# A change to a kernel

A Trainium2 kernel in raw Bass. Each change is traced through the code before it is run; then its result is given, and at the end why.

## The inputs

From the reference program:

~~~python
D_MODEL = 1024
BATCH = 1
SEQ = 512
DEPTH = 1
SB_HEADS = 8
SB_HEAD_DIM = 64
SB_WIDTH = SB_HEADS * SB_HEAD_DIM
SB_BLOCK = 128
GDN_HEADS = 4
GDN_HEAD_DIM = 128
GDN_WIDTH = GDN_HEADS * GDN_HEAD_DIM
GDN_CONV = 4
GDN_CHUNK = 64
D_MIX = SB_WIDTH + GDN_WIDTH
D_IN = 3 * SB_WIDTH + 4 * GDN_WIDTH + 2 * GDN_HEADS
PEER_HEADS = 8
PEER_NKEYS = 128
PEER_EXPERTS = PEER_NKEYS * PEER_NKEYS
PEER_DKEY = 256
PEER_HALF = PEER_DKEY // 2
PEER_TOPK = 16
PEER_TOKEN_BLOCK = 128
EPS = 1e-6
kernel_name = 'hybrid_stickbreak_gdn_peer'
_drawn_inputs = setup_inputs
def setup_inputs(seed: int = 0) -> dict:
    key = jax.random.key(seed)
    ks = jax.random.split(key, 17)
    f32 = jnp.float32
    L = DEPTH
    def nrm(k, shape, scale):
        return jax.random.normal(k, shape, f32) * scale
    def gain(k, shape):
        return 1.0 + 0.02 * jax.random.normal(k, shape, f32)
    dt = jnp.exp(jax.random.uniform(ks[8], (L, GDN_HEADS), f32, math.log(1e-3), math.log(1e-1)))
    return {
        'x': jax.random.normal(ks[0], (BATCH, SEQ, D_MODEL), f32),
        'norm1_g': gain(ks[1], (L, D_MODEL)),
        'w_in': nrm(ks[2], (L, D_MODEL, D_IN), D_MODEL ** -0.5),
        'sb_q_norm_g': gain(ks[3], (L, SB_HEAD_DIM)),
        'sb_k_norm_g': gain(ks[4], (L, SB_HEAD_DIM)),
        'sb_out_norm_g': gain(ks[5], (L, SB_HEAD_DIM)),
        'gdn_conv_w': nrm(ks[6], (L, GDN_CONV, 3 * GDN_WIDTH), GDN_CONV ** -0.5),
        'gdn_a_log': jnp.log(jax.random.uniform(ks[7], (L, GDN_HEADS), f32, 1.0, 16.0)),
        'gdn_dt_bias': dt + jnp.log(-jnp.expm1(-dt)),
        'gdn_out_norm_g': gain(ks[9], (L, GDN_HEAD_DIM)),
        'w_out': nrm(ks[10], (L, D_MIX, D_MODEL), D_MIX ** -0.5),
        'norm2_g': gain(ks[11], (L, D_MODEL)),
        'peer_w_q': nrm(ks[12], (L, D_MODEL, PEER_HEADS * PEER_DKEY), D_MODEL ** -0.5),
        'peer_keys1': nrm(ks[13], (L, PEER_HEADS, PEER_NKEYS, PEER_HALF), PEER_HALF ** -0.5),
        'peer_keys2': nrm(ks[14], (L, PEER_HEADS, PEER_NKEYS, PEER_HALF), PEER_HALF ** -0.5),
        'peer_u': nrm(ks[15], (L, PEER_EXPERTS, D_MODEL), D_MODEL ** -0.5),
        'peer_v': nrm(ks[16], (L, PEER_EXPERTS, D_MODEL), PEER_TOPK ** -0.5),
    }
def setup_inputs(seed=0):
    import zlib
    import numpy as np
    out = dict(_drawn_inputs(seed))
    spreads = {}
    factors = {'sb_q_norm_g': 5.552,
     'sb_k_norm_g': 6.448,
     'sb_out_norm_g': 3.399,
     'gdn_out_norm_g': 15.256,
     'norm2_g': 13.034}
    for name, (base, spread) in spreads.items():
        noise = np.random.default_rng([zlib.crc32(name.encode()), seed]).standard_normal(out[name].shape)
        drawn = base * np.exp(spread * noise) if base else spread * noise
        out[name] = __import__('jax').numpy.asarray(drawn.astype(out[name].dtype))
    for name, factor in factors.items():
        out[name] = (out[name] * factor).astype(out[name].dtype)
    return out
~~~

## The kernel

This version passes the check below. Parts that the changes do not touch are left out, as marked.

~~~python
import math
from contextlib import ExitStack
import concourse.bass as bass
from concourse import mybir
ALU = mybir.AluOpType
ACT = mybir.ActivationFunctionType
AX = mybir.AxisListType
F32 = mybir.dt.float32
I32 = mybir.dt.int32
U32 = mybir.dt.uint32
P = 128
D = 1024
T = 512
NT = T // P
DC = D // P
SBH, SBD = 8, 64
SBW = SBH * SBD
GH, GD = 4, 128
GW = GH * GD
CONV = 4
EPS = 1e-6
COL_GQ, COL_Z = 3 * SBW, 3 * SBW + 3 * GW
COL_AB = COL_Z + GW
PH, NKEYS, HALF, TOPK = 8, 128, 128, 16
KEY_BITS = 7
NS = 2 * PH
SEL = PH * TOPK
NEG = -1.0e30
LOWEST = -3.0e38
NL = 7
KB = 256
GT = 2
NG = NT // GT
TG = GT * P
BLOCK_COL = {"gq": COL_GQ, "gk": COL_GQ + GW, "gv": COL_GQ + 2 * GW, "z": COL_Z,
             "sq": 0, "sk": SBW, "sv": 2 * SBW}
CHANNELS = ("gq", "gk", "gv")
BY_TOKENS = ("z", "sk", "sq", "sv")
DHALF = DC // 2
BLOCKS = [["gk", "gq", "gv", "z", "sk", "sq", "sv"], ["sk", "sq", "sv", "gk", "gq", "gv", "z"]]
WCOLS = 256
NBLK = 2 * len(BLOCKS[0])
NUNIT = 2 * NBLK
WRING = [3, 2]
AT_ONCE = [4, 2, 1, 1]
def step_heads(t, i):
    n = AT_ONCE[t]
    return [i % 2 + 2 * (hh + n * (i // 2)) for hh in range(n)]
UH = 2
UK = UH * TOPK
NQ = P // UK
LAG = UK + 4
UNITS = NT * PH // UH
ZG, ZW = 36, 32
CHOOSE_AT, CHOOSE_EVERY = SEL - 20, 14
LINKS = 13
def link_places():
    at = {}
    first = {(i, h): (i - 1) * SEL + CHOOSE_AT + CHOOSE_EVERY * h for i in range(1, NT) for h in range(PH)}
    first.update({(0, h): 24 + CHOOSE_EVERY * (h - 3) for h in range(3, PH)})
    first[0, 2] = 9
    for choice, n in first.items():
        for link in range(LINKS):
            at.setdefault(n + link, []).append(choice + (link,))
    for link in range(LINKS):
        at.setdefault(1 + link // 2, []).append((0, 1, link))
    return at
LINK_AT = link_places()
CHOICES = [(0, 0)] + sorted({choice[:2] for links in LINK_AT.values() for choice in links})
SOFT_BEFORE = 8
WEIGH_BEFORE, WEIGH_AFTER = [UK - 4, UK - 3, UK - 2], [1, 2, 3]
PAIRS = 9 * UK
QUAD = 4
QUADS = (NT * SEL - PAIRS) // QUAD
QUAD_ROWS = 9
SINGLE = NT * SEL - QUAD
LATE = NT * SEL - 8
HEAD_SOFT = 6
SOFT = {UK * (k + 1) - SOFT_BEFORE: k for k in range(PAIRS // UK)}
def consumed():
    count, out = 0, {}
    for n in range(NT * SEL + LAG):
        k, j = divmod(n - LAG, UK)
        if 0 <= k < PAIRS // UK and j % NQ == NQ - 1:
            for jj in range(j - NQ + 1, j + 1):
                count += 1
                out["v", k * UK + jj] = count
        q = (n - QUAD_ROWS - PAIRS) // QUAD
        if (n - QUAD_ROWS) % QUAD == 0 and 0 <= q < QUADS:
            for j in range(QUAD):
                count += 1
                out["pair", PAIRS + QUAD * q + j] = count
    return out
CONSUMED = consumed()
PAIR_KB = [130 + 8 * a for a in range(9)] + [48 + 8 * a for a in range(4)] + [16 + 8 * a for a in range(4)] + [203]
def pair_slots():
    free = {}
    for a in range(5):
        free[13 + a] = max(CONSUMED["v", n] for n in range(PAIRS) if n % 10 in (2 * a, 2 * a + 1))
    out, turns = {}, [0] * len(PAIR_KB)
    for n in range(PAIRS, NT * SEL):
        p = n - PAIRS
        slot = p if p < 13 else min(free, key=free.get)
        turns[slot] += 1
        out[n] = slot, turns[slot], free.get(slot, 0)
        free[slot] = CONSUMED["pair", n]
    return out
PAIR_AT = pair_slots()
def spread(main, extra):
    out, j = [], 0
    for i, m in enumerate(main):
        out.append(m)
        want = len(extra) * (i + 1) // len(main)
        out += extra[j:want]
        j = want
    return out
def unit(g, u):
    b, k = divmod(u, 2)
    return BLOCKS[g][b // 2], b % 2, k
def is_rest(g, u):
    name, part, _ = unit(g, u)
    return name in BY_TOKENS and part == 1
def unit_of(g, name, part, k):
    return 4 * BLOCKS[g].index(name) + 2 * part + k
def inverse(t):
    return [("bc", t, 0), ("kk", t, 0)] + [(kind, t, lv) for lv in range(NL) for kind in ("x", "y")]
def recur(t):
    return [("nw", t, 0), ("vn", t, 0), ("os", t, 0), ("st", t, 0), ("on", t, 0)]
def stick(tiles, ahead):
    steps = [(t, i) for t in tiles for i in range(SBH // AT_ONCE[t])]
    out = []
    for k in range(len(steps) + ahead + 1):
        for kind, behind in (("z", 0), ("r", ahead), ("o", ahead + 1), ("sp", 1)):
            if 0 <= k - behind < len(steps):
                out.append((kind,) + steps[k - behind])
    return out
STICKS = [step[1:] for tiles in ([0, 1], [2, 3]) for step in stick(tiles, 2) if step[0] == "z"]
def route(t):
    return [[("h2T", t, 0)], [("h2T", t, 1)], [("q", t, 0)], [("qt", t, 0), ("q", t, 1)], [("s", t, 0), ("qt", t, 1), ("q", t, 2)],
            [("s", t, 1), ("qt", t, 2), ("q", t, 3)], [("s", t, 2), ("qt", t, 3)], [("s", t, 3)]]
ROUTE = [0, 1, 4, 8, 12, 16, 20, 23]
def by_tokens(t, i):
    return t > 0 or i > 1
def first_group():
    after = {0: [("ga", 0, 0)], 1: [("silu", 0, 0), ("ga", 0, 1)], 4: [("silu", 0, 3), ("sqr", 0, 0)],
             5: [("ss", 0, 0), ("silu", 0, 4), ("ga", 0, 2)], 8: [("silu", 0, 7), ("sqr", 0, 1)],
             9: [("ss", 0, 1), ("silu", 0, 8)],
             10: [("silu", 0, 9), ("qk", 0, 0), ("qk", 1, 0)], 13: [("mv", 0, 0)], 14: [("mv", 1, 0), ("mk", 0, 0)],
             15: [("mk", 1, 0)], 18: [("sn", 0, 1)], 19: [("sn", 1, 1)], 20: [("sback", 0, 1)],
             21: [("sback", 1, 1)], 22: [("sn", 0, 0)], 23: [("sn", 1, 0)], 24: [("sback", 0, 0)], 25: [("sback", 1, 0)]}
# ... lines 151 to 171 left out
ON_AT = 2
HELD = {("st", 1, 0): 0, ("on", 1, 0): ON_AT, ("add", 1, 0): 9, ("add", 1, 1): 9, ("n2", 1, 0): 9}
LAST_QUERIES = {26: [("q", 0, 3)], 28: [("qt", 0, 3)], 29: [("s", 0, 3)], 33: [("q", 1, 2)], 34: [("qt", 1, 2)],
# ... lines 175 to 192 left out
SCALE_AT, BEGIN = 32, 40
DELTA = 143
LEVELS = DELTA + 8
RECUR = LEVELS + 4 * NL
MIXED = RECUR + 20
END = MIXED + 14
# ... lines 199 to 231 left out
    kind, t, i = step
# ... lines 233 to 237 left out
    if kind in ("kk", "x", "mk", "nw", "os") or kind == "mix" and t < GT:
        return [a]
    if kind in ("qk", "y", "mv", "vn", "st"):
# ... lines 241 to 247 left out
    if kind in ("q1", "s1"):
# ... lines 249 to 251 left out
    if kind in ("h2T", "q", "qt", "s"):
# ... lines 253 to 255 left out
    if kind in ("mix", "wo") or kind == "sback" and t >= GT:
        return [2 + turn % 2]
    if kind in ("ht", "rb", "proj", "ss", "sback") or kind == "ga" and i != 1:
        return [turn % 4 if t == 0 or kind == "sback" else 2 + turn % 2]
    return []
def layer_kernel(nc, x, norm1_g, w_in, w_ab, sb_q_norm_g, sb_k_norm_g, sb_out_norm_g, gdn_conv_w, gdn_a_log,
# ... lines 262 to 267 left out
    BEFORE, AT = first_group(), places()
    ORDER = BEFORE + [step for n in sorted(AT) for step in AT[n]]
# ... lines 270 to 278 left out
    BEFORE_USES = {b: max(n for step, (bb, n) in USE.items() if bb == b) for b in range(8)}
    UNITS_DONE = [step for step in ORDER if step[0] == "proj" and unit(step[1], step[2])[0] in CHANNELS]
    NORMED = [step for step in ORDER if step[0] == "sn"]
    HALVED = [step[1:] for step in ORDER if step[0] == "proj" and unit(*step[1:])[0] in BY_TOKENS and unit(*step[1:])[1:] == (0, 1)]
    with ExitStack() as ctx:
        def sb(name, shape, dt=F32):
            return ctx.enter_context(nc.sbuf_tensor(name, shape, dt))
        def sem(name):
            return ctx.enter_context(nc.semaphore(name))
        arena = sb("arena", [P, 211 * KB])
        def at(kb, *shape):
            n = math.prod(shape)
            o = int(kb * KB)
            v = arena[:, o:o + n]
            if len(shape) == 2:
                v = v.rearrange("p (a b) -> p a b", a=shape[0])
            elif len(shape) == 3:
                v = v.rearrange("p (a b c) -> p a b c", a=shape[0], b=shape[1])
            return v
        xs = at(0, NT, D)
        S = at(189, GH, P)
# ... lines 300 to 330 left out
        def of_tiles(i0, i1, i2, i3):
            return [at(k, GH, P) for k in (i0, i1, i2, i3)]
# ... lines 333 to 341 left out
        w_q_h = [[at(k + 4 * c, NS * HALF // 2) for c in range(DC)] for k in (16, 138)]
        w_q_s = [at(138 + 8 * c, NS * HALF) for c in range(DC)]
        keysT = at(130, NS, NKEYS)
        UB, VB = 8, 10
# ... lines 346 to 348 left out
        FIRST = 10
        first_row = [at(k, D) for k in (8, 12, 80, 84, 174, 122, 126, 170, 178, 182)]
        EARLY, EARLY_AT = 8, 29
        zrows = [at(80, UK * ZG), at(84.5, UK * ZG)]
        eid = [at(89 + 0.5 * i, SEL).bitcast(U32) for i in range(2)]
        gates = [at(90 + 0.5 * i, SEL) for i in range(2)]
        dots, gel, wt = (at(91 + 0.5 * i, SEL) for i in range(3))
# ... lines 356 to 359 left out
        best, esum, erec = (at(94.5 + i * 0.0625, TOPK) for i in (0, 3, 4))
# ... lines 361 to 368 left out
        diag_w = [at(106 + 2 * i, QUAD, P) for i in range(2)]
        quad_w = [at(94.8125 + 0.0625 * i, QUAD) for i in range(2)]
        qs = [at(110, NS, P), at(122, NS, P)]
        h2T = [at(k, DC, P) for k in (118, 182, 118, 118)]
        iota = sb("iota", [P, TOPK], U32)
        ident = sb("ident", [P, P])
# ... lines 375 to 391 left out
        psum = ctx.enter_context(nc.psum_tensor("psum", [P, 8, 512], F32))
# ... lines 393 to 404 left out
        s = {n: sem(n) for n in (
            "ident_rdy", "consts", "g1_in", "par_in", "wab_in", "wout_in", "wo_part", "wq_in", "keys_in", "g2_in",
            "halved", "xss_rdy", "eps_rdy", "x0_rdy", "root_rdy", "diag_rdy", "conv_done", "silu_done", "gsq_rdy", "rs_rdy", "gate_dve", "gate_act",
            "sq_rdy", "snorm", "qd_rdy", "decT_add", "dec_rdy", "s_rdy", "on_rdy", "osq_rdy", "osum_rdy", "oroot_rdy", "nsum_rdy", "nroot_rdy", "osn_rdy",
            "l_rdy", "sp_rdy", "r_ps",
            "h2_half", "h2p_rdy", "e_out", "u_free", "v_free",
            "eight", "linked", "weighed", "gel_rdy", "z_clear", "e_head", "recip", "gel4", "scaled", "spread", "last_spread", "y_half", "y_out", "late_added", "last_out", "stored")}
        def filled(kind, t, i=0, slot=0):
            b, n = USE[kind, t, i, slot]
            return bank_full[b], n
        def read(kind, t, i=0, slot=0):
            b, n = USE[kind, t, i, slot]
            return bank_read[b], n
        def bank_for(kind, t, i=0, slot=0):
            return bank[USE[kind, t, i, slot][0]]
        def heads(v):
            return v.rearrange("p (h i) -> p h i", h=GH)
        def half_of(v, lv, second):
            return v.rearrange("p (n two z) -> p n two z", two=2, z=1 << lv)[:, :, second]
        def halves_of(v, lv, second):
            return v.rearrange("p h (n two z) -> p (h n) two z", two=2, z=1 << lv)[:, :, second]
        def linked(t, h, link):
            return s["linked"], CHOICES.index((t, h)) * LINKS + link + 1
        def turned(g, dc):
            return read("ht", g, dc if g else dc // 2)
        def of(g):
            return slice(g * GT, (g + 1) * GT)
        def u_place(n):
            if n >= PAIRS:
                slot, turn_, _ = PAIR_AT[n]
                return pair_row[slot][:, 0:D], pair_in[slot], turn_
            if n < FIRST:
                return first_row[n], first_in[n], 1
            return u_row[(n - FIRST) % UB], u_in[(n - FIRST) % UB], (n - FIRST) // UB + 1
        def v_place(n):
            return v_row[n % VB], v_in[n % VB], n // VB + 1, CONSUMED["v", n - VB] if n >= VB else 0
        def unit_rows(j):
            group, place = j % NQ, j // NQ
            return group, place, group * (UK // NQ) + place
# ... lines 444 to 452 left out
        def _(sp):
            def w_block(g, b):
                block_ = BLOCK_COL[BLOCKS[g][b // 2]] // WCOLS + b % 2
                slot = b % WRING[g]
                if b >= WRING[g]:
                    last = 2 * (b - WRING[g]) + 1
                    if unit(g, last)[0] in BY_TOKENS and not is_rest(g, last):
                        sp.wait_ge(s["halved"], HALVED.index((g, last)) + 1)
                    else:
                        sp.wait_ge(*filled("proj", g, last))
                sp.dma_start(wbuf[g][slot], w_in[block_]).then_inc(w_block_in[g][slot], 16)
# ... lines 464 to 531 left out
            def tri(dst, src, op, base, cm, step, fill):
                return pool.affine_select(out=dst, in_=src, compare_op=op, fill=fill, base=base,
                                          pattern=[[step, P]], channel_multiplier=cm)
# ... lines 535 to 595 left out
            def gather_v(k, j):
                n = k * UK + j
                at_ = unit_rows(j)[2]
                if j == 0:
                    pool.wait_ge(*linked(k * UH // PH, k * UH % PH + UH - 1, 12))
                row, landed, _, free = v_place(n)
                if free > 0:
                    pool.wait_ge(s["v_free"], free)
                pool.indirect_dma_start(row, None, v_d,
                                        bass.IndirectOffsetOnAxis(ap=eidT[k % (2 * PH // UH)][:, at_:at_ + 1], axis=0)
                                        ).then_inc(landed, 16)
# ... lines 607 to 644 left out
        def _(pe):
            def claim(kind, t, i=0, slot=0):
                b, n = USE[kind, t, i, slot]
                if n > 1:
                    pe.wait_ge(bank_read[b], n - 1)
                return bank[b]
# ... lines 651 to 830 left out
            def step_(kind, t, i):
# ... lines 832 to 904 left out
                elif kind == "h2T":
                    ps = claim("h2T", t, i)
                    pe.wait_ge(s["h2_half"], 2 * t + i + 1)
                    for c in range(4):
                        mm = pe.transpose(ps[:, c * P:(c + 1) * P], h2[t][:, (4 * i + c) * P:(4 * i + c + 1) * P], ident[:])
                    mm.then_inc(filled("h2T", t, i)[0], 1)
                elif kind == "q":
                    ps = claim("q", t, i)
                    if i == 0:
                        for a in range(2):
                            pe.wait_ge(*read("h2T", t, a))
                    if i % 2 == 0:
                        pe.wait_ge(s["wq_in"], 16 * DC * (3 if t >= GT else 1 + i // 2))
# ... lines 918 to 928 left out
                elif kind == "q1":
                    ps = claim("q1", 0, i)
                    if i == 0:
                        for a in range(2):
                            pe.wait_ge(*read("h2T", 0, a))
                        pe.wait_ge(s["wq_in"], 16 * DC)
                    for j in range(2 * i, 2 * i + 2):
                        for c in range(DC):
                            mm = pe.matmul(ps[:, j * P:(j + 1) * P], w_q_h[0][c][:, j * HALF:(j + 1) * HALF], h2T[0][:, c],
                                           start=c == 0, stop=c == DC - 1)
                    mm.then_inc(filled("q1", 0, i)[0], 1)
                elif kind == "s1":
                    ps = claim("s1", 0, i)
                    pe.wait_ge(*read("q1", 0, i))
                    pe.wait_ge(s["keys_in"], 16)
                    for j in range(2 * i, 2 * i + 2):
                        mm = pe.matmul(ps[:, j * NKEYS:(j + 1) * NKEYS], qs[0][:, j], keysT[:, j], start=True, stop=True)
                    mm.then_inc(filled("s1", 0, i)[0], 1)
                elif kind == "qt":
                    ps = claim("qt", t, i)
                    pe.wait_ge(*read("q", t, i))
                    for j in range(4):
                        mm = pe.transpose(ps[:, j * P:(j + 1) * P], qs[t % 2][:, 4 * i + j], ident[:])
# ... lines 952 to 961 left out
            def load_y(i):
                if 0 < i < NT - 1:
                    pe.wait_ge(s["y_out"], 2 * i)
                else:
                    for b in y_bank[i]:
                        pe.wait_ge(bank_read[b], BEFORE_USES[b])
                for half in range(2):
                    pe.wait_ge(*read("wo", i, half))
                    pe.matmul(bank[y_bank[i][half]], ident[:] if i == NT - 1 else swap, xs[:, i, half * 512:(half + 1) * 512], start=True,
                              stop=False, skip_group_check=True)
            def rows(k, j):
                if j == 0:
                    pe.wait_ge(s["weighed"], 6 * (k + 1))
                last = k % (SEL // UK) == SEL // UK - 1 and j + NQ == UK
                for half, jj in [(half, jj) for half in range(2) for jj in range(j, j + NQ)]:
# ... lines 977 to 985 left out
                                   start=False, stop=last, skip_group_check=True)
                    if half:
                        mm.then_inc(s["v_free"], 1)
                    elif last and jj == j + NQ - 1:
                        mm.then_inc(s["y_half"], 1)
            def quad_rows(q):
                if q < QUADS - 1:
                    pe.wait_ge(s["spread"], q + 1)
                for j in range(QUAD):
                    n = PAIRS + QUAD * q + j
                    if q == QUADS - 1:
                        pe.wait_ge(s["last_spread"], j + 1)
                    i, c = divmod(n, SEL)
                    if n >= SINGLE:
                        pe.wait_ge(last_in[n - SINGLE], 16)
                    row = pair_row[PAIR_AT[n][0]]
                    for half in range(2 if n < LATE else 1):
                        mm = pe.matmul(bank[y_bank[i][half]], diag_w[q % 2][:, j], row[:, D + half * 512:D + (half + 1) * 512],
                                       start=False, stop=c == SEL - 1 or half == 1 and n == LATE - 1, skip_group_check=True)
                        if half == 0 and c == SEL - 1 and n < LATE:
                            mm.then_inc(s["y_half"], 1)
                    mm.then_inc(s["v_free"], 1)
            pe.wait_ge(s["ident_rdy"], 1)
            for step in BEFORE:
                step_(*step)
            for n in range(NT * SEL + LAG):
# ... lines 1012 to 1025 left out
        def _(act):
            def gate_steps(g, i):
                tiles = of(g)
                if i == 1:
                    act.wait_ge(s["par_in"], 16 * len(pars))
                    act.preload_act_table_set("natural_log_exp_and_others")
                    if g == 0:
# ... lines 1033 to 1065 left out
            def silu(g, u):
                name, part, k = unit(g, u)
                n = UNITS_DONE.index(("proj", g, u))
                act.wait_ge(s["conv_done"], n + 1)
                dst = {"gk": gkT, "gq": gqT, "gv": gvT}[name][g][:, 2 * part + k]
                act.activation(dst, conv[g][n % 2], ACT.Silu).then_inc(s["silu_done"], 1)
# ... lines 1072 to 1098 left out
            def step_(kind, t, i):
# ... lines 1100 to 1154 left out
                elif kind == "bc":
                    act.wait_ge(*filled("bc", t))
                    if t == 3:
                        for i in range(SBH // AT_ONCE[3]):
                            act.wait_ge(*filled("o", 3, i))
                    act.activation(qdT[t], heads(bank_for("bc", t)), ACT.Exp).then_inc(s["qd_rdy"], 1)
                    act.wait_ge(*read("bc", t))
                    for h in range(GH):
# ... lines 1163 to 1178 left out
                elif kind in ("nw", "vn"):
                    act.wait_ge(*filled(kind, t))
                    act.copy((nwT if kind == "nw" else nv)[t], heads(bank_for(kind, t))).then_inc(read(kind, t)[0], 1)
                elif kind == "os":
                    act.wait_ge(*filled("os", t))
                    if t == 3:
                        act.wait_ge(s["on_rdy"], 3)
                    act.activation(og_sq[t], bank_for("os", t), ACT.Square)
                    act.copy(og[g][:, t % GT], bank_for("os", t)).then_inc(read("os", t)[0], 1)
                elif kind == "osn":
                    act.drain()
                    act.activation(osb_sq[t], osb[g] if t >= GT else osb[g][:, t], ACT.Square).then_inc(s["osq_rdy"], 1)
                    if t < GT:
                        act.wait_ge(s["osum_rdy"], t + 1)
                        act.activation(oroot, st[:, 1, 0:GH + SBH], ACT.Ln)
                        act.drain()
                        act.activation(oroot, oroot, ACT.Exp, scale=-0.5).then_inc(s["oroot_rdy"], 1)
                elif kind == "n2" and t < GT:
                    act.wait_ge(s["nsum_rdy"], t + 1)
                    act.activation(nroot, st[:, 1, 0:1], ACT.Ln)
                    act.drain()
                    act.activation(nroot, nroot, ACT.Exp, scale=-0.5).then_inc(s["nroot_rdy"], 1)
                elif kind == "mix":
                    act.wait_ge(*filled("mix", t, i))
# ... lines 1203 to 1207 left out
                elif kind == "h2T":
                    act.wait_ge(*filled("h2T", t, i))
                    if t == 1 and i == 0:
                        act.wait_ge(s["u_free"], FIRST)
                    elif t and i == 0:
                        act.wait_ge(*filled("q", t - 1, 3))
                    act.copy(h2T[t][:, 4 * i:4 * i + 4], heads(bank_for("h2T", t, i))).then_inc(read("h2T", t, i)[0], 1)
                elif kind == "q":
                    act.wait_ge(*filled("q", t, i))
                    if t >= 2:
                        act.wait_ge(*linked(t - 2, PH - 1, 3))
                    elif t == 1 and i == 0:
                        act.wait_ge(s["u_free"], 7)
                    act.copy(qs[t % 2][:, 4 * i:4 * i + 4], heads(bank_for("q", t, i))).then_inc(read("q", t, i)[0], 1)
                elif kind in ("q1", "s1"):
                    act.wait_ge(*filled(kind, 0, i))
                    two = slice(2 * i, 2 * i + 2)
                    act.copy(qs[0][:, two], heads(bank_for(kind, 0, i))[:, two]).then_inc(read(kind, 0, i)[0], 1)
                    if kind == "s1" and i == 0:
                        load_h2(0)
                elif kind == "qt":
                    act.wait_ge(*filled("qt", t, i))
                    act.copy(qs[t % 2][:, 4 * i:4 * i + 4], heads(bank_for("qt", t, i))).then_inc(read("qt", t, i)[0], 1)
                elif kind == "s":
                    act.wait_ge(*filled("s", t, i))
                    act.copy(qs[t % 2][:, 4 * i:4 * i + 4], heads(bank_for("s", t, i))).then_inc(read("s", t, i)[0], 1)
            def soft(k):
                v = gates[k * UK // SEL % 2][:, k * UK % SEL:k * UK % SEL + UK]
                act.wait_ge(*linked(k * UH // PH, k * UH % PH + UH - 1, 7))
                act.activation(v, v, ACT.Exp).then_inc(s["e_out"], 1)
            def finish(i):
                for half in range(2):
                    if half:
                        act.wait_ge(s["v_free"], SEL * (i + 1))
                    else:
                        act.wait_ge(s["y_half"], i + 1)
                    act.copy(xs[:, i, half * 512:(half + 1) * 512], bank[y_bank[i][half]]).then_inc(s["y_out"], 1)
            def load_h2(i):
                act.wait_ge(s["h2_half"], 2 * i + 2)
                if 0 < i < NT - 1:
                    act.wait_ge(s["u_free"], i * SEL)
                else:
                    for b in (4, 5) if i == 0 else (0, 1):
                        act.wait_ge(bank_read[b], BEFORE_USES[b])
                for half in range(2):
                    ins = act.copy(h2p[i][:, half * 512:(half + 1) * 512], h2[i][:, half * 512:(half + 1) * 512])
                ins.then_inc(s["h2p_rdy"], 1)
            def gelu(k):
                c = slice(k % (SEL // UK) * UK, (k % (SEL // UK) + 1) * UK)
                act.wait_ge(s["u_free"], (k + 1) * UK)
                act.activation(gel[:, c], dots[:, c], ACT.Gelu).then_inc(s["gel_rdy"], 1)
            def soft_head(hp):
                i, c = divmod(PAIRS + TOPK * hp, SEL)
                v = gates[i % 2][:, c:c + TOPK]
                act.preload_act_table_set("natural_log_exp_and_others")
                act.wait_ge(*linked(i, c // TOPK, 7))
                act.activation(v, v, ACT.Exp, accum_out=esum[:, 4 + hp % 4:5 + hp % 4]).then_inc(s["e_head"], 1)
                act.preload_act_table_set("gelu_and_others")
            def gelu_quad(q):
                n = PAIRS + QUAD * q
                c = n % SEL
                act.wait_ge(s["u_free"], n + QUAD)
                act.activation(gel[:, c:c + QUAD], dots[:, c:c + QUAD], ACT.Gelu).then_inc(s["gel4"], 1)
            def spread_quad(q):
                act.wait_ge(s["scaled"], q + 1)
                if q >= 2:
                    act.wait_ge(s["v_free"], CONSUMED["pair", PAIRS + QUAD * (q - 1) - 1])
                which = ident[:] if PAIRS + QUAD * q >= (NT - 1) * SEL else swap
                for j in range(QUAD):
                    ins = act.activation(diag_w[q % 2][:, j], which, ACT.Copy, scale=quad_w[q % 2][:, j:j + 1])
                    if q == QUADS - 1:
                        ins.then_inc(s["last_spread"], 1)
                if q < QUADS - 1:
                    ins.then_inc(s["spread"], 1)
            for step in BEFORE:
                step_(*step)
            for n in range(NT * SEL + 1):
                i, c = divmod(n, SEL)
                if i and c == 0 and i < NT - 1:
                    load_h2(i)
                if n and n % UK == 0 and n <= PAIRS:
                    gelu(n // UK - 1)
                    if n < PAIRS:
                        act.preload_act_table_set("natural_log_exp_and_others")
                if n > PAIRS and (n - PAIRS) % QUAD == 0:
                    gelu_quad((n - PAIRS) // QUAD - 1)
                if n > PAIRS + QUAD and (n - PAIRS) % QUAD == 2:
                    spread_quad((n - PAIRS) // QUAD - 1)
                if n == PAIRS + 10:
                    load_h2(NT - 1)
                if i in (1, 2) and c == LAG:
                    finish(i - 1)
                if n == (NT - 1) * SEL + QUAD_ROWS + 2:
                    finish(NT - 2)
                if (n + HEAD_SOFT) % TOPK == 0 and PAIRS <= n + HEAD_SOFT < NT * SEL:
                    soft_head((n + HEAD_SOFT - PAIRS) // TOPK)
                if n in SOFT:
                    soft(SOFT[n])
                for step in AT.get(n, []):
                    step_(*step)
            spread_quad(QUADS - 1)
            act.wait_ge(s["v_free"], NT * SEL)
            act.copy(xs[:, NT - 1, 0:512], bank[y_bank[NT - 1][0]]).then_inc(s["y_out"], 1)
            act.wait_ge(s["last_out"], 1)
            act.dma_start(out_d[:, NT - 1, 512:1024], xs[:, NT - 1, 512:1024]).then_inc(s["stored"], 16)
        @block.vector
        def _(dve):
# ... lines 1315 to 1330 left out
            def newton(dst, root, w):
                t = st[:, 2, 0:dst.shape[-1]]
                dve.scalar_tensor_tensor(t, root, -0.5, w, ALU.mult, ALU.mult)
                dve.drain()
                dve.tensor_tensor(t, t, root, ALU.mult)
                dve.drain()
                dve.scalar_tensor_tensor(dst, t, 1.5, root, ALU.add, ALU.mult)
                dve.drain()
# ... lines 1339 to 1359 left out
            def conv_unit(g, u):
# ... lines 1361 to 1363 left out
                if n == 0:
                    dve.wait_ge(s["consts"], 1)
                    dve.wait_ge(s["par_in"], 16 * len(pars))
                r, c, w = raw[g][n % 2], conv[g][n % 2], cwc[:, ch]
                dve.wait_ge(*read("proj", g, u))
# ... lines 1369 to 1588 left out
            def step_(kind, t, i):
                g = t // GT
                if kind == "xsc":
                    scale_x(t)
                elif kind == "ht" and t == 0:
                    if i == 0:
                        dve.wait_ge(s["g1_in"], 16)
                        dve.wait_ge(*filled("rb", 0))
                        dve.tensor_copy(conv[0][1], bank_for("rb", 0)[:, 0:TG]).then_inc(read("rb", 0)[0], 1)
                        dve.drain()
                    dve.wait_ge(*filled("ht", 0, i))
                    for c in range(2):
                        ins = dve.scalar_tensor_tensor(hT[0][:, 2 * i + c], bank_for("ht", 0, i)[:, c * TG:(c + 1) * TG], g1c[:, 2 * i + c:2 * i + c + 1],
                                                       conv[0][1], ALU.mult, ALU.mult)
                    ins.then_inc(read("ht", 0, i)[0], 1)
                elif kind == "proj" and unit(t, i)[0] in CHANNELS:
                    conv_unit(t, i)
                elif kind == "ga":
                    gate_steps(t, i)
                elif kind == "ss":
                    lengths(t, i)
                elif kind == "sn":
                    dve.wait_ge(s["sq_rdy"], NORMED.index(("sn", t, i)) + 1)
                    v, sq = stage["sk" if i else "sq"][g], squares[g]
                    if g == 0:
                        v, sq = v[:, t], sq[:, t]
                    norm_heads(v, sq, 1.0 if i else SBD ** -0.5).then_inc(s["snorm"], 1)
                elif kind == "sp":
                    attention(t, i)
                elif kind == "osn" and t >= GT:
                    dve.wait_ge(s["osq_rdy"], t + 1)
                    norm_heads(osb[g] if t >= GT else osb[g][:, t], osb_sq[t], 1.0).then_inc(s["osn_rdy"], 1)
                elif kind == "add":
                    dve.wait_ge(*filled("wo", t, i))
                    xv = xs[:, t, i * 512:(i + 1) * 512]
                    dve.tensor_tensor(xv, xv, bank_for("wo", t, i), ALU.add).then_inc(read("wo", t, i)[0], 1)
                    if t < GT:
                        square_half(t, i)
                elif kind == "n2":
                    norm2(t)
                elif kind == "choose":
                    choose_first(i)
                elif kind in ("bc", "kk", "qk", "x", "y", "st", "on"):
                    delta(kind, t, i)
# ... lines 1633 to 1719 left out
            def choose_rest(scores, pair_, pair_rest, first):
# ... lines 1721 to 1751 left out
                dve.scalar_tensor_tensor(eid[0][:, last], ids[:, 0:8], float(NKEYS), ids[:, 8:16], ALU.mult, ALU.add
                                         ).then_inc(s["linked"], LINKS)
            def weigh(k, link):
                c = slice(k * UK % SEL, k * UK % SEL + UK)
                v = gates[k * UK // SEL % 2][:, c].rearrange("p (h k) -> p h k", h=UH)
                if link == 0:
                    dve.wait_ge(s["e_out"], k + 1)
                else:
                    dve.wait_ge(s["weighed"], 6 * k + link)
                if link == 0:
                    ins = dve.tensor_reduce(esum[:, 0:UH], v, AX.X, ALU.add)
                elif link == 1:
                    ins = dve.reciprocal(erec[:, 0:UH], esum[:, 0:UH])
                elif link == 2:
                    ins = dve.tensor_tensor(v, v, erec[:, 0:UH].unsqueeze(2).to_broadcast([P, UH, TOPK]), ALU.mult)
                elif link == 3:
                    dve.wait_ge(s["gel_rdy"], k + 1)
                    ins = dve.tensor_tensor(wt[:, c].rearrange("p (h k) -> p h k", h=UH), gel[:, c].rearrange("p (h k) -> p h k", h=UH), v,
                                            ALU.mult)
                elif link == 4:
                    ins = dve.transpose(wT, wt[:, c])
                else:
                    if k >= 2:
                        dve.wait_ge(s["v_free"], (k - 1) * UK)
                    else:
                        dve.wait_ge(s["z_clear"], 1)
                    ins = dve.tensor_tensor(zrows[k % 2].rearrange("p (g x) -> p g x", x=ZG)[:, :, 0:NQ].rearrange("p (a b) x -> p a b x", a=NQ),
                                            wT.rearrange("p (a b) -> p a b", a=NQ).unsqueeze(3).to_broadcast([P, NQ, UK // NQ, NQ]),
                                            quarter.unsqueeze(1).unsqueeze(1).to_broadcast([P, NQ, UK // NQ, NQ]), ALU.mult)
                ins.then_inc(s["weighed"], 1)
            def weigh_head(hp):
                dve.wait_ge(s["e_head"], hp + 1)
                dve.reciprocal(erec[:, 4 + hp % 4:5 + hp % 4], esum[:, 4 + hp % 4:5 + hp % 4]).then_inc(s["recip"], 1)
            def scale_quad(q):
                n = PAIRS + QUAD * q
                i, c = divmod(n, SEL)
                hp = (n - PAIRS) // TOPK
                dve.wait_ge(s["gel4"], q + 1)
                dve.wait_ge(s["recip"], hp + 1)
                if q >= 2:
                    dve.wait_ge(s["spread"], q - 1)
                dve.scalar_tensor_tensor(quad_w[q % 2], gel[:, c:c + QUAD], erec[:, 4 + hp % 4:5 + hp % 4], gates[i % 2][:, c:c + QUAD],
                                         ALU.mult, ALU.mult).then_inc(s["scaled"], 1)
            def add_late(n):
                q, j = divmod(n - PAIRS, QUAD)
                row, w = pair_row[PAIR_AT[n][0]][:, D + 512:2 * D], quad_w[q % 2][:, j:j + 1]
                dve.wait_ge(s["scaled"], q + 1)
                if n >= SINGLE:
                    dve.wait_ge(last_in[n - SINGLE], 16)
                if n == LATE:
                    ins = dve.tensor_scalar(late_sum, row, w, None, ALU.mult)
                else:
                    dve.wait_ge(s["late_added"], n - LATE)
                    ins = dve.scalar_tensor_tensor(late_sum, row, w, late_sum, ALU.mult, ALU.add)
                ins.then_inc(s["late_added"], 1)
            dve.memset(S, 0.0).then_inc(s["s_rdy"], 1)
            for step in BEFORE:
                if step not in HELD:
                    step_(*step)
            dve.wait_ge(s["h2p_rdy"], 1)
            for n in range(NT * SEL):
                i, c = divmod(n, SEL)
                if i and c == 0:
                    dve.wait_ge(s["h2p_rdy"], i + 1)
                row, landed, times = u_place(n)
                dve.wait_ge(landed, 16 * times)
                dve.tensor_tensor_reduce(row, row, h2p[i], 1.0, 0.0, ALU.mult, ALU.add, dots[:, c:c + 1]).then_inc(s["u_free"], 1)
                for step in HELD:
                    if HELD[step] == n:
                        step_(*step)
                for step in AT.get(n, []):
                    step_(*step)
                for link in LINK_AT.get(n, []):
                    choose(*link)
                if UK <= n < PAIRS + UK and c % UK in WEIGH_AFTER:
                    weigh(n // UK - 1, WEIGH_AFTER.index(c % UK) + 3)
                if n < PAIRS and c % UK in WEIGH_BEFORE:
                    weigh(n // UK, WEIGH_BEFORE.index(c % UK))
                if n >= PAIRS and c % TOPK == 0:
                    weigh_head((n - PAIRS) // TOPK)
                if n > PAIRS + QUAD and (n - PAIRS) % QUAD == (0 if n >= SINGLE else 1):
                    scale_quad((n - PAIRS) // QUAD - 1)
            for n in range(LATE, SINGLE):
                add_late(n)
                if n == LATE:
                    scale_quad(QUADS - 1)
            for n in range(SINGLE, NT * SEL):
                add_late(n)
            dve.wait_ge(s["v_free"], CONSUMED["pair", LATE - 1])
            dve.wait_ge(s["late_added"], NT * SEL - LATE)
            dve.tensor_tensor(xs[:, NT - 1, 512:1024], bank[y_bank[NT - 1][1]], late_sum, ALU.add).then_inc(s["last_out"], 1)
_OUTS = ((1, T, D), "float32")
def kernel(**inputs):
    import numpy as _np
    import concourse.bacc as _bacc
    from concourse import mybir as _mybir
    from concourse.bass_utils import run_bass_kernel_spmd as _run
    a = {k: _np.asarray(v) for k, v in inputs.items()}
    w = a["w_in"][0].reshape(DC, P, -1).transpose(1, 0, 2)
    blocks = w[:, :, :COL_AB].reshape(P, DC, COL_AB // WCOLS, WCOLS).transpose(2, 0, 1, 3).copy()
    for name in BY_TOKENS:
        c = BLOCK_COL[name]
        for half in range(2):
            blocks[c // WCOLS + half] = w[:, half * DHALF:(half + 1) * DHALF, c:c + 2 * WCOLS].reshape(P, DC, WCOLS)
    a["w_in"] = blocks
    a["w_ab"] = w[:, :, COL_AB:]
    a["norm1_g"] = a["norm1_g"][0].reshape(DC, P).T
    a["gdn_conv_w"] = a["gdn_conv_w"][0].reshape(CONV, 3 * GH, P).transpose(2, 1, 0)
    keys = _np.stack([a.pop("peer_keys1")[0], a.pop("peer_keys2")[0]], 1)
    a["peer_uv"] = _np.concatenate([a["peer_u"][0], a["peer_v"][0]], 1)
    a["keys_t"] = keys.reshape(1, NS, NKEYS, HALF).transpose(0, 1, 3, 2)
    nc = _bacc.Bacc("TRN2", target_bir_lowering=False, num_devices=1, dynamic_dma_scratch_size=8192)
    arrays, args = {}, []
    for name in ("x", "norm1_g", "w_in", "w_ab", "sb_q_norm_g", "sb_k_norm_g", "sb_out_norm_g", "gdn_conv_w", "gdn_a_log",
                 "gdn_dt_bias", "gdn_out_norm_g", "w_out", "norm2_g", "peer_w_q", "keys_t", "peer_u", "peer_v", "peer_uv"):
        v = _np.ascontiguousarray(a[name])
        arrays[f"in_{name}"] = v
        args.append(nc.dram_tensor(f"in_{name}", v.shape, _mybir.dt.from_np(v.dtype), kind="ExternalInput").ap())
    out = nc.dram_tensor("out_0", _OUTS[0], _mybir.dt.from_np(_np.dtype(_OUTS[1])), kind="ExternalOutput").ap()
    layer_kernel(nc, *args, out)
    r = _run(nc, [arrays], core_ids=[0])
    return r.results[0]["out_0"]
~~~

## The check

Each version is built for the chip and then run in the instruction-level simulator with its race detector on. The run must end, and the outputs must be finite and agree with the reference within bounds. A version can fail by a data race, a semaphore race, a deadlock, NaN or inf, wrong values, a read of memory that it has not written, or a refusal by the build. The simulator fills memory that was never written with NaN and refuses most reads of bytes that still belong to an earlier tile.

## Change 1, to the kernel above

~~~diff
--- before.py
+++ after.py
@@ -74,7 +74,8 @@
 QUADS = (NT * SEL - PAIRS) // QUAD
 QUAD_ROWS = 9
 SINGLE = NT * SEL - QUAD
-LATE = NT * SEL - 8
+ALONE = NT * SEL - 2 * QUAD
+LATE = [ALONE, ALONE + 1] + list(range(SINGLE, NT * SEL))
 HEAD_SOFT = 6
 SOFT = {UK * (k + 1) - SOFT_BEFORE: k for k in range(PAIRS // UK)}
 def consumed():
@@ -408,7 +409,7 @@
             "sq_rdy", "snorm", "qd_rdy", "decT_add", "dec_rdy", "s_rdy", "on_rdy", "osq_rdy", "osum_rdy", "oroot_rdy", "nsum_rdy", "nroot_rdy", "osn_rdy",
             "l_rdy", "sp_rdy", "r_ps",
             "h2_half", "h2p_rdy", "e_out", "u_free", "v_free",
-            "eight", "linked", "weighed", "gel_rdy", "z_clear", "e_head", "recip", "gel4", "scaled", "spread", "last_spread", "y_half", "y_out", "late_added", "last_out", "stored")}
+            "eight", "linked", "weighed", "gel_rdy", "z_clear", "e_head", "recip", "gel4", "scaled", "spread", "gel1", "row_scaled", "row_spread", "y_half", "y_out", "late_added", "last_out", "stored")}
         def filled(kind, t, i=0, slot=0):
             b, n = USE[kind, t, i, slot]
             return bank_full[b], n
@@ -934,7 +935,7 @@
                         pe.wait_ge(s["wq_in"], 16 * DC)
                     for j in range(2 * i, 2 * i + 2):
                         for c in range(DC):
-                            mm = pe.matmul(ps[:, j * P:(j + 1) * P], w_q_h[0][c][:, j * HALF:(j + 1) * HALF], h2T[0][:, c],
+                            mm = pe.matmul(ps[:, j % 4 * P:(j % 4 + 1) * P], w_q_h[0][c][:, j * HALF:(j + 1) * HALF], h2T[0][:, c],
                                            start=c == 0, stop=c == DC - 1)
                     mm.then_inc(filled("q1", 0, i)[0], 1)
                 elif kind == "s1":
@@ -942,7 +943,7 @@
                     pe.wait_ge(*read("q1", 0, i))
                     pe.wait_ge(s["keys_in"], 16)
                     for j in range(2 * i, 2 * i + 2):
-                        mm = pe.matmul(ps[:, j * NKEYS:(j + 1) * NKEYS], qs[0][:, j], keysT[:, j], start=True, stop=True)
+                        mm = pe.matmul(ps[:, j % 4 * NKEYS:(j % 4 + 1) * NKEYS], qs[0][:, j], keysT[:, j], start=True, stop=True)
                     mm.then_inc(filled("s1", 0, i)[0], 1)
                 elif kind == "qt":
                     ps = claim("qt", t, i)
@@ -989,20 +990,20 @@
                     elif last and jj == j + NQ - 1:
                         mm.then_inc(s["y_half"], 1)
             def quad_rows(q):
-                if q < QUADS - 1:
+                if q < QUADS - 2:
                     pe.wait_ge(s["spread"], q + 1)
                 for j in range(QUAD):
                     n = PAIRS + QUAD * q + j
-                    if q == QUADS - 1:
-                        pe.wait_ge(s["last_spread"], j + 1)
+                    if n >= ALONE:
+                        pe.wait_ge(s["row_spread"], n - ALONE + 1)
                     i, c = divmod(n, SEL)
                     if n >= SINGLE:
                         pe.wait_ge(last_in[n - SINGLE], 16)
                     row = pair_row[PAIR_AT[n][0]]
-                    for half in range(2 if n < LATE else 1):
+                    for half in range(1 if n in LATE else 2):
                         mm = pe.matmul(bank[y_bank[i][half]], diag_w[q % 2][:, j], row[:, D + half * 512:D + (half + 1) * 512],
-                                       start=False, stop=c == SEL - 1 or half == 1 and n == LATE - 1, skip_group_check=True)
-                        if half == 0 and c == SEL - 1 and n < LATE:
+                                       start=False, stop=c == SEL - 1 or half == 1 and n == SINGLE - 1, skip_group_check=True)
+                        if half == 0 and c == SEL - 1 and n < ALONE:
                             mm.then_inc(s["y_half"], 1)
                     mm.then_inc(s["v_free"], 1)
             pe.wait_ge(s["ident_rdy"], 1)
@@ -1221,8 +1222,8 @@
                     act.copy(qs[t % 2][:, 4 * i:4 * i + 4], heads(bank_for("q", t, i))).then_inc(read("q", t, i)[0], 1)
                 elif kind in ("q1", "s1"):
                     act.wait_ge(*filled(kind, 0, i))
-                    two = slice(2 * i, 2 * i + 2)
-                    act.copy(qs[0][:, two], heads(bank_for(kind, 0, i))[:, two]).then_inc(read(kind, 0, i)[0], 1)
+                    two = slice(2 * i % 4, 2 * i % 4 + 2)
+                    act.copy(qs[0][:, 2 * i:2 * i + 2], heads(bank_for(kind, 0, i))[:, two]).then_inc(read(kind, 0, i)[0], 1)
                     if kind == "s1" and i == 0:
                         load_h2(0)
                 elif kind == "qt":
@@ -1275,10 +1276,16 @@
                 which = ident[:] if PAIRS + QUAD * q >= (NT - 1) * SEL else swap
                 for j in range(QUAD):
                     ins = act.activation(diag_w[q % 2][:, j], which, ACT.Copy, scale=quad_w[q % 2][:, j:j + 1])
-                    if q == QUADS - 1:
-                        ins.then_inc(s["last_spread"], 1)
-                if q < QUADS - 1:
-                    ins.then_inc(s["spread"], 1)
+                ins.then_inc(s["spread"], 1)
+            def row_alone(n):
+                q, j = divmod(n - PAIRS, QUAD)
+                c = n % SEL
+                act.wait_ge(s["u_free"], n + 1)
+                act.activation(gel[:, c:c + 1], dots[:, c:c + 1], ACT.Gelu).then_inc(s["gel1"], 1)
+                if j == 0:
+                    act.wait_ge(s["v_free"], CONSUMED["pair", PAIRS + QUAD * (q - 1) - 1])
+                act.wait_ge(s["row_scaled"], n - ALONE + 1)
+                act.activation(diag_w[q % 2][:, j], ident[:], ACT.Copy, scale=quad_w[q % 2][:, j:j + 1]).then_inc(s["row_spread"], 1)
             for step in BEFORE:
                 step_(*step)
             for n in range(NT * SEL + 1):
@@ -1289,10 +1296,14 @@
                     gelu(n // UK - 1)
                     if n < PAIRS:
                         act.preload_act_table_set("natural_log_exp_and_others")
-                if n > PAIRS and (n - PAIRS) % QUAD == 0:
+                if PAIRS < n <= ALONE and (n - PAIRS) % QUAD == 0:
                     gelu_quad((n - PAIRS) // QUAD - 1)
-                if n > PAIRS + QUAD and (n - PAIRS) % QUAD == 2:
+                if PAIRS + QUAD < n < ALONE and (n - PAIRS) % QUAD == 2:
                     spread_quad((n - PAIRS) // QUAD - 1)
+                if n == ALONE:
+                    spread_quad(QUADS - 3)
+                if n > ALONE:
+                    row_alone(n - 1)
                 if n == PAIRS + 10:
                     load_h2(NT - 1)
                 if i in (1, 2) and c == LAG:
@@ -1305,7 +1316,6 @@
                     soft(SOFT[n])
                 for step in AT.get(n, []):
                     step_(*step)
-            spread_quad(QUADS - 1)
             act.wait_ge(s["v_free"], NT * SEL)
             act.copy(xs[:, NT - 1, 0:512], bank[y_bank[NT - 1][0]]).then_inc(s["y_out"], 1)
             act.wait_ge(s["last_out"], 1)
@@ -1792,16 +1802,25 @@
                     dve.wait_ge(s["spread"], q - 1)
                 dve.scalar_tensor_tensor(quad_w[q % 2], gel[:, c:c + QUAD], erec[:, 4 + hp % 4:5 + hp % 4], gates[i % 2][:, c:c + QUAD],
                                          ALU.mult, ALU.mult).then_inc(s["scaled"], 1)
+            def scale_row(n):
+                q, j = divmod(n - PAIRS, QUAD)
+                c = n % SEL
+                dve.wait_ge(s["gel1"], n - ALONE + 1)
+                if j == 0:
+                    dve.wait_ge(s["spread"], q - 1)
+                hp = (n - PAIRS) // TOPK
+                dve.scalar_tensor_tensor(quad_w[q % 2][:, j:j + 1], gel[:, c:c + 1], erec[:, 4 + hp % 4:5 + hp % 4], gates[1][:, c:c + 1],
+                                         ALU.mult, ALU.mult).then_inc(s["row_scaled"], 1)
             def add_late(n):
                 q, j = divmod(n - PAIRS, QUAD)
                 row, w = pair_row[PAIR_AT[n][0]][:, D + 512:2 * D], quad_w[q % 2][:, j:j + 1]
-                dve.wait_ge(s["scaled"], q + 1)
+                dve.wait_ge(s["row_scaled"], n - ALONE + 1)
                 if n >= SINGLE:
                     dve.wait_ge(last_in[n - SINGLE], 16)
-                if n == LATE:
+                if n == LATE[0]:
                     ins = dve.tensor_scalar(late_sum, row, w, None, ALU.mult)
                 else:
-                    dve.wait_ge(s["late_added"], n - LATE)
+                    dve.wait_ge(s["late_added"], LATE.index(n))
                     ins = dve.scalar_tensor_tensor(late_sum, row, w, late_sum, ALU.mult, ALU.add)
                 ins.then_inc(s["late_added"], 1)
             dve.memset(S, 0.0).then_inc(s["s_rdy"], 1)
@@ -1814,6 +1833,12 @@
                 if i and c == 0:
                     dve.wait_ge(s["h2p_rdy"], i + 1)
                 row, landed, times = u_place(n)
+                if n == ALONE:
+                    scale_quad(QUADS - 3)
+                elif ALONE < n < SINGLE:
+                    scale_row(n - 1)
+                    if n > ALONE + 1:
+                        add_late(n - 2)
                 dve.wait_ge(landed, 16 * times)
                 dve.tensor_tensor_reduce(row, row, h2p[i], 1.0, 0.0, ALU.mult, ALU.add, dots[:, c:c + 1]).then_inc(s["u_free"], 1)
                 for step in HELD:
@@ -1829,16 +1854,15 @@
                     weigh(n // UK, WEIGH_BEFORE.index(c % UK))
                 if n >= PAIRS and c % TOPK == 0:
                     weigh_head((n - PAIRS) // TOPK)
-                if n > PAIRS + QUAD and (n - PAIRS) % QUAD == (0 if n >= SINGLE else 1):
+                if PAIRS < n < ALONE and (n - PAIRS) % QUAD == 0:
                     scale_quad((n - PAIRS) // QUAD - 1)
-            for n in range(LATE, SINGLE):
+                if n >= SINGLE:
+                    scale_row(n - 1)
+            scale_row(NT * SEL - 1)
+            for n in LATE[2:]:
                 add_late(n)
-                if n == LATE:
-                    scale_quad(QUADS - 1)
-            for n in range(SINGLE, NT * SEL):
-                add_late(n)
-            dve.wait_ge(s["v_free"], CONSUMED["pair", LATE - 1])
-            dve.wait_ge(s["late_added"], NT * SEL - LATE)
+            dve.wait_ge(s["v_free"], CONSUMED["pair", SINGLE - 1])
+            dve.wait_ge(s["late_added"], len(LATE))
             dve.tensor_tensor(xs[:, NT - 1, 512:1024], bank[y_bank[NT - 1][1]], late_sum, ALU.add).then_inc(s["last_out"], 1)
 _OUTS = ((1, T, D), "float32")
 def kernel(**inputs):
~~~

### Trace

1. Hunks in order.
 - Constants: `LATE` becomes a list; `ALONE` is new.
 - Semaphores: `last_spread` goes; `gel1`, `row_scaled`, `row_spread` come.
 - PE `q1`/`s1` and ACT `q1`/`s1`: PSUM columns are taken modulo 4.
 - PE `quad_rows`: wait per row from `ALONE` on; which rows skip half 1.
 - ACT: `spread_quad` always increments `spread`; `row_alone` is new; loop conditions change; the trailing `spread_quad(QUADS - 1)` goes.
 - DVE: `scale_row` is new, `add_late` waits differ, loop conditions and tail change. Buffers: `gel`, `quad_w`, `diag_w`, `late_sum`.

2. Numbers. NT*SEL = 512, PAIRS = 9*32 = 288, QUADS = 224/4 = 56, SINGLE = 508, ALONE = 504. LATE = [504, 505, 508, 509, 510, 511]. Rows 504..507 are quad 54 (`q % 2` = 0); rows 508..511 are quad 55 (`q % 2` = 1).

3. `q1`/`s1`. For i = 0 the columns are j = 0, 1; for i = 1 they are 2, 3; `j % 4` leaves both alone. On ACT, `2 * i % 4` parses as (2i)%4, giving 0 and 2, while `qs[0][:, 2 * i:2 * i + 2]` keeps the same destination. A larger i would now fold into one 512-column bank, with reader and writer folded alike. Same values either way.

4. Is every quad and row processed exactly once on ACT? `gelu_quad` runs for n = 292..504, giving quads 0..53. `spread_quad` runs for n = 294..502, giving (214//4)-1 = 52 at the end; n == 504 adds `spread_quad(QUADS - 3)` = 53, after `gelu_quad(53)` in the same trip. `row_alone(n - 1)` runs for n = 505..512, rows 504..511, since the range is `NT * SEL + 1`. Complete.

5. The same on DVE. `PAIRS < n < ALONE` gives n = 292..500, quads 0..52; quad 53 is scaled at the head of n = 504. `scale_row` runs at n = 505, 506, 507 for 504, 505, 506; n = 508..511 after the reduce for 507..510; then `scale_row(NT * SEL - 1)`. Eight rows in ascending order, so `row_scaled >= n - ALONE + 1` names the right increment. `add_late(n - 2)` runs at 506 and 507 for 504 and 505, and the tail takes 508..511. Six adds, matching `len(LATE)`.

6. `scale_quad` moved one trip earlier, from remainder 1 to 0: can it wait on something DVE has yet to do? At n = 292 quad 0 needs `gel4 >= 1`, hence `u_free >= 292`, which the reduce of row 291 supplies. `recip >= 1` comes from `weigh_head(0)` at n = 288. At n = 300 quad 2 needs `spread >= 1`, from ACT n = 294, which asks `scaled >= 1`, issued by DVE at 292. At n = 372 quad 20 needs `spread >= 19`, from ACT n = 366. `soft_head(6)` at ACT n = 378 waits for link 7 of the choice begun at DVE n = 364, hence DVE n = 371; that precedes nothing circular. No cycle here.

7. Is there a cycle in the ending? At DVE 504 `scale_quad(53)` needs `gel4 >= 54`, which ACT gives after `u_free >= 504`, from row 503. ACT `spread_quad(53)` then needs `scaled >= 54` and `v_free` up to row 495, quad 51, which PE runs on `spread >= 52`. DVE 505 needs `gel1 >= 1`: `row_alone(504)` issues the gelu ahead of its other waits, on `u_free >= 505` from the reduce at 504. DVE 506 needs `gel1 >= 2`, so `row_alone(504)` must finish: its `v_free` target is row 499 (quad 52, needing `spread >= 53`) and `row_scaled >= 1`, issued at DVE 505. `scale_row(507)` at 508 needs `u_free >= 508`, from row 507; `scale_row(508)` at 509 comes after reduce 508. `row_alone(508)` needs row 503 consumed, which needs `spread >= 54`, issued at ACT 504. Everything resolves.

8. WAR on `quad_w`. `scale_row(504)` writes `quad_w[0][:, 0]`; its previous reader is `spread_quad(52)`, and `dve.wait_ge(s["spread"], q - 1)` asks 53, the 53rd increment being quad 52. `scale_row(508)` asks 54, quad 53, the last reader of `quad_w[1]`. Later columns follow on the same engine after that wait, and no writer touches them again.

9. WAR on `diag_w`. Slot 0 was last read by quad 52; `CONSUMED["pair", PAIRS + QUAD * 53 - 1]` is row 499, its last row. Slot 1 for quad 55 awaits row 503. PE waits `row_spread >= n - 503`, one increment per row in ACT order. The removed `last_spread` had its only printed wait replaced by this, and quads below 54 still have `spread`, which receives 54 increments.

10. Do the scalars and reads on DVE have completion waits? `erec` slot 4 + 13%4 serves rows 496..511; DVE waited `recip >= 14` in `scale_quad(52)`. The Trainium skill's Vector page warns that program order alone does not make a same-engine read-after-write safe; `add_late` reads `quad_w` after `row_scaled >= n - ALONE + 1`, and reads `late_sum` after `late_added >= LATE.index(n)` (1 for 505, 2 for 508, 5 for 511). `gel` columns go through `gel1`. `gates[1]` agrees with i = 3, 3%2 = 1.

11. Has the V half of rows 504 and 505 landed when DVE reads it? DVE waited `landed` for those rows before their reduces, on `pair_in`. Rows 508..511 wait for `last_in`, as PE does. `gather_pair` is left out. Rows 504..507 on PE reach `row_spread` through `row_scaled`, `gel1` and `u_free`, which follow that landing.

12. Half 1 of the last tile. PE skips rows 504, 505, 508..511 for half 1 and runs 506 and 507, stopping at n == 507. DVE adds exactly the six skipped rows. The final add waits `v_free >= CONSUMED["pair", 507]`, and rows after 507 write only half 0. Per the skill's PSUM page collisions are per bank and quadrant; `y_bank[i][half]` separates the halves. `y_half` for tile 2 comes at n = 383 < 504, and row 511 is excluded as earlier.

13. Could `late_sum` hold live bytes at n = 506? Formerly its first write came after all reduces; now reduces 506..511 remain, which read `h2p[3]` and U rows. Its address is left out, so this stays unsettled and gives no fault on the printed lines. The printed references to `LATE` all suit the list. Two extra semaphores are small against the 256 on the core, of which some are reserved.

14. Weighing. No count, column or wait fails. The riskiest new access is `scale_row` overwriting `quad_w` column by column while ACT still spreads; `dve.wait_ge(s["spread"], q - 1)` closes it. What remains is the unseen placement of `late_sum`. The forecast is a pass.

Verdict before the run: it passes the check (chance of passing: 83 in 100).

### Result

The version passed the check. It also gave the right result on a Trainium2 chip.

## Why change 1 passed

A near version deadlocked:

~~~text
DeadlockException: Deadlock detected!
simulate(): machine quiescent with 49 timeline(s) still parked — deadlock:
  core 0 I-11491: parked on SemWait { wait: SyncWait { sync_type: semaphore, id: 225, ant_name: Some("gel4"), wait_mode: sem_ge_imm, wait_value: Some(2), wait_reg: None }, receive_overhead_ns: 11 }
  core 0 I-204: parked on SemWait { wait: SyncWait { sync_type: semaphore, id: 232, ant_name: Some("y_out"), wait_mode: sem_ge_imm, wait_value: Some(5), wait_reg: None }, receive_overhead_ns: 0 }
[cut]
~~~

From that version to this one:

~~~diff
--- before.py
+++ after.py
@@ -1855,5 +1855,5 @@
                 if n >= PAIRS and c % TOPK == 0:
                     weigh_head((n - PAIRS) // TOPK)
-                if PAIRS + QUAD < n < ALONE and (n - PAIRS) % QUAD == 0:
+                if PAIRS < n < ALONE and (n - PAIRS) % QUAD == 0:
                     scale_quad((n - PAIRS) // QUAD - 1)
                 if n >= SINGLE:
~~~

The place easiest to break is the first trip of the moved scaling. On DVE, `if PAIRS < n < ALONE and (n - PAIRS) % QUAD == 0:` first holds at n = 292, which gives `scale_quad(0)`. Its `scaled` increment is the one that ACT's `spread_quad(0)`, at n = 294, waits for with `act.wait_ge(s["scaled"], q + 1)`.

The near version had `PAIRS + QUAD < n`. PAIRS + QUAD is 292, so the strict bound drops n = 292; the first trip is n = 296 and calls `scale_quad(1)`. Quad 0 is never scaled and `scaled` stays 0. ACT stops at n = 294, before `gelu_quad(1)` at n = 296, so `gel4` stays at 1. DVE waits in `scale_quad(1)` for `gel4` >= 2, the value in the message for I-11491. ACT's own parked wait is not among the printed lines, so its half comes from the code. I-204, parked on `y_out` >= 5, is likely a later store waiting downstream.

The rule comes from the code: each quad must be scaled once, ahead of the spread that counts on it. With quads 0 to 52 in the loop, quad 53 at `if n == ALONE:` and rows 504 to 511 in `scale_row`, every count is met. That this version is right on a chip is stated; the near version on a chip is not run.

The trace in hindsight. Step 5 decided it: `PAIRS < n < ALONE` gives n = 292 to 500, quads 0 to 52, and quad 53 follows at n = 504. Step 6 tested exactly the first trip, quad 0 at n = 292 and `spread_quad(0)` at n = 294, where the near version stops. Step 7 cleared the ending, rows 504 to 511. Step 13 left open the address of `late_sum`, whose first write now precedes the reduces of rows 506 to 511; the passing check shows no fault from it in this run. Steps 11 and 13 leaned on left-out lines, `gather_pair` and the placement of `late_sum`, and said so.

To carry over. When a loop's remainder test is moved so that a step fires one trip earlier, recompute the first trip against its strict lower bound, and check that the first index still gets the increment that another engine's first wait counts on.
